# A change to a kernel

A Trainium2 kernel in raw Bass. Each change is traced through the code before it is run; then its result is given, and at the end why.

## The inputs

From the reference program:

~~~python
D_MODEL = 1024
BATCH = 1
SEQ = 512
DEPTH = 2
N_Q_HEADS = 8
N_KV_HEADS = 2
HEAD_DIM = 64
Q_GROUP = N_Q_HEADS // N_KV_HEADS
WINDOW = 128
BLOCK = 128
ROPE_THETA = 500000.0
ROT_DIM = HEAD_DIM // 4
ATTN_WIDTH = N_Q_HEADS * HEAD_DIM
KV_WIDTH = N_KV_HEADS * HEAD_DIM
NEG_INF = -1e30
CONV_WIDTH = D_MODEL // 2
CONV_K = 3
SSM_WIDTH = D_MODEL // 2
SSM_GROUP = 16
SSM_GROUPS = SSM_WIDTH // SSM_GROUP
SSM_STATE = 64
DT_MIN = 1e-3
DT_MAX = 1e-1
N_BRANCH = 3
GATE_WIDTH = N_BRANCH * D_MODEL
FFN_HIDDEN = -(-8 * D_MODEL // (3 * 256)) * 256
NORM_EPS = 1e-6
IN_SIZES = (ATTN_WIDTH, KV_WIDTH, KV_WIDTH, CONV_WIDTH, CONV_WIDTH, CONV_WIDTH, SSM_WIDTH, GATE_WIDTH)
IN_COLS = sum(IN_SIZES)
IN_SPLITS = tuple(int(v) for v in np.cumsum(IN_SIZES)[:-1])
DEPTH_2 = 1
V_DIM = 2 * HEAD_DIM
N_HEADS = D_MODEL // V_DIM
D_QK = 2 * N_HEADS * HEAD_DIM
D_V = N_HEADS * V_DIM
D_CONV = D_MODEL
CONV_WIDTH_2 = 31
D_FF = 4 * D_MODEL
N_BRANCH_2 = 2
N_MOD = 6
Q_BLOCK = 128
def setup_inputs(seed=0):
    out = dict(first_inputs(seed))
    for name, value in second_inputs(seed + 1).items():
        if name != "x":
            out[name + "_2"] = value
    return out
def setup_inputs(seed=0):
    import zlib
    import numpy as np
    out = dict(_drawn_inputs(seed))
    spreads = {}
    factors = {'ssm_a_re': 200.0,
     'lambda_q2_2': 8.0,
     'lambda_k2_2': 8.0,
     'b_gate': 4.754,
     'attn_sinks': 3.469,
     'ssm_a_im': 40.224,
     'ssm_b_re': 55.024,
     'ssm_b_im': 55.296,
     'ssm_c_re': 56.288,
     'ssm_c_im': 55.144,
     'ssm_log_dt': 44.096}
    for name, (base, spread) in spreads.items():
        noise = np.random.default_rng([zlib.crc32(name.encode()), seed]).standard_normal(out[name].shape)
        drawn = base * np.exp(spread * noise) if base else spread * noise
        out[name] = __import__('jax').numpy.asarray(drawn.astype(out[name].dtype))
    for name, factor in factors.items():
        out[name] = (out[name] * factor).astype(out[name].dtype)
    return out
~~~

## The kernel

This version passes the check below. Parts that the changes do not touch are left out, as marked.

~~~python
import concourse.bass as bass
from concourse import mybir
from contextlib import ExitStack, contextmanager
import math
F32 = mybir.dt.float32
F32R = mybir.dt.float32r
ALU = mybir.AluOpType
ACT = mybir.ActivationFunctionType
AX = mybir.AxisListType
P = 128
T = 512
NB = T // P
D = 1024
KD = D // P
# ... lines 15 to 19 left out
NQ, NKV, HD = 8, 2, 64
# ... lines 21 to 24 left out
STEP = 4
# ... lines 26 to 30 left out
TAPS = 31
PAD = TAPS - 1
# ... lines 33 to 38 left out
for _n, _w in (("b_gate", 24), ("conv_w", 12), ("ssm_d", 4), ("a_re", 16),
               ("a_im", 16), ("log_dt", 16), ("sinks", 8)):
    P1[_n] = (_at, _at + _w)
    _at += _w
# ... lines 43 to 45 left out
for _n, _w in (("norm_final", 8), ("c", 8), ("b_ada", 48), ("pre_norm1", 8), ("post_norm1", 8),
               ("conv_b", 8), ("conv_ln_g", 8), ("conv_ln_b", 8), ("conv_b_out", 8), ("head_norm", 1),
               ("pre_norm2", 8), ("post_norm2", 8), ("conv_w", 248), ("lambdas", 256)):
    P2[_n] = (_at, _at + _w)
    _at += _w
NP2 = _at
# ... lines 52 to 58 stand in the diff
NCONST = _at
ROUND = 1.5 * 2.0 ** 23
TWO_PI = 2.0 * math.pi
# ... lines 62 to 64 left out
    def __init__(self, eng, sem, reached=0):
        self.eng, self.sem, self.base, self.k = eng, sem, 0, reached
    def done(self, ins):
        ins.then_inc(self.sem, 1)
        self.k += 1
        self.eng.wait_ge(self.sem, self.base + self.k)
# ... lines 71 to 81 left out
def build(nc, d):
    with ExitStack() as top:
# ... lines 84 to 87 left out
        def sem(name):
            s = top.enter_context(nc.semaphore(name))
            all_sems.append(s)
            return s
# ... lines 92 to 95 left out
        ident = sb(top, "ident", [P, P])
        band = sb(top, "band", [P, 2 * P])
# ... lines 98 to 109 left out
        ps = top.enter_context(nc.psum_tensor("ps", [P, 8, T], F32))
# ... lines 111 to 123 left out
        small_in = sem("small_in")
# ... lines 125 to 151 left out
        before = [0]
        def place(u, turn0):
            return (before[0] + u) % SLOTS, turn0 + (before[0] + u) // SLOTS
        def load_unit(sp, u, src, turn0=0):
# ... lines 156 to 159 left out
            dst = raw[:, s, :].rearrange("p (k n) -> p k n", k=k)
            assert k * n == UNIT
            sp.dma_start(dst, src.rearrange("(k p) n -> p k n", p=P)).then_inc(raw_in[s], 16)
        def round_unit(act, u, turn0=0):
# ... lines 164 to 167 left out
            act.activation(w_hi[:, s, :], raw[:, s, :], ACT.Copy).then_inc(hi_done[s], 1)
# ... lines 169 to 202 left out
        def dve_add_squares(dve, steps, sq, before=0, turn=0):
# ... lines 204 to 208 left out
        def pe_sum(pe, sq, bank, sem_in=None, value=0, n_sq=1):
            if sem_in is not None:
                pe.wait_ge(sem_in, value)
            for n in range(NB):
# ... lines 213 to 216 left out
        def dve_mean(dve, bank, turn, c_mean, width=NB, div=D):
            dve.wait_ge(sums_done, turn + 1)
            c_mean.done(dve.tensor_scalar(rstd[:, 0:width], ps[:, bank, 0:width], 1.0 / div, EPS, ALU.mult, ALU.add))
        def pool_rsqrt(pool, turn, width=NB):
            pool.wait_ge(mean_done, turn + 1)
            pool.tensor_tensor(rstd[:, 0:width], rstd[:, 0:width], neg_half[:, 0:width], ALU.pow).then_inc(rstd_done, 1)
        def pe_spread(pe, src, bank, sem_in, turn):
            pe.wait_ge(sem_in, turn + 1)
            for n in range(NB):
                ins = pe.matmul(ps[:, bank, n * P:(n + 1) * P], src[:, n:n + 1].to_broadcast([P, P]), ident[:, :],
# ... lines 227 to 265 left out
        def act_keep_row(act, row):
            act.wait_ge(spread, 1)
            act.activation(row, ps[:, SPREAD_BANK, :], ACT.Copy).then_inc(row_kept, 1)
        def act_normed(act, tiles, src, h_hi):
            for kt in tiles:
                act.wait_ge(normed, kt + 1)
                act.activation(h_hi[:, kt, :], src[:, kt, :], ACT.Copy).then_inc(h_hi_done, 1)
# ... lines 273 to 329 left out
        ITEMS = [(n, g) for n in range(NB) for g in range(NKV)]
# ... lines 331 to 348 left out
        c7_full = sem("c7_full")
# ... lines 350 to 393 left out
        glu_done = sem("glu_done")
        rope_sin = sem("rope_sin")
        tap_made = sem("tap_made")
# ... lines 397 to 402 stand in the diff
        ada_th = sem("ada_th")
        ada_step = sem("ada_step")
        ada_used = sem("ada_used")
# ... lines 406 to 421 left out
        def mixer1(l, loaded, rounded, following):
# ... lines 423 to 425 left out
            with ExitStack() as st:
# ... lines 427 to 436 left out
                rot = sb(st, "rot", [P, P])
                trow = sb(st, "trow", [P, NC])
                sin_t = sb(st, "sin_t", [P, T])
# ... lines 440 to 445 left out
                cos_t = m[:, 7, :]
# ... lines 447 to 449 left out
                vtok = qkv[:, 6 * T:7 * T].rearrange("p (n c) -> p n c", n=NB)
# ... lines 451 to 466 left out
                pt = trig[:, 1, :].rearrange("p (h b q) -> p h b q", h=4, b=2)
# ... lines 468 to 474 left out
                def emptied(eng, gi):
                    eng.wait_ge(acc_free[gi % 2], gi // 2 + 1)
                with nc.Block() as block:
                    @block.sync
                    def _(sp):
                        if l == 0:
# ... lines 481 to 486 left out
                            for t, n in ((ident, "ident"), (band, "band")):
# ... lines 488 to 490 left out
                        for t, src in ((rot[:, :], d["const"][:, CONST["rot1"][0]:CONST["rot1"][1]]),
                                       (trow[:, :], d["const"][:, CONST["t"][0]:CONST["t"][0] + NC]),
                                       (cos_t, d["const"][:, CONST["cos1"][0]:CONST["cos1"][1]]),
                                       (sin_t[:, :], d["const"][:, CONST["sin1"][0]:CONST["sin1"][1]]),
                                       (bT[:, :, :, :], d["bT"][l, :, :, :, :]), (cT[:, :, :, :], d["cT"][l, :, :, :, :]),
                                       (bS, d["bS"][l, :, :, :])):
                            sp.dma_start(t, src).then_inc(small_in, 16)
# ... lines 498 to 528 left out
                    def _(pe):
                        def rotate(i, src):
                            if i >= 2:
                                pe.wait_ge(c7_free, i - 1)
                            pe.matmul(ps[:, 7 - i % 2, :], rot[:, :], src, start=True, stop=True).then_inc(c7_full, 1)
                        def matrices(ct):
# ... lines 535 to 537 left out
                            for part in range(2):
                                for n in range(STEP - 1):
                                    for j in range(4):
                                        s = 4 * ct + j
                                        pe.matmul(ps[32 * j:32 * j + 32, 6 + part, n * P:(n + 1) * P],
                                                  LAM[STEP - 2 - n][part][:, l, s:s + 1].to_broadcast([P, 32]), ident[:, :],
                                                  start=True, stop=True)
                            pe.wait_ge(c_powers, ct + 1)
                            for j in range(4):
                                r = slice(32 * j, 32 * j + 32)
# ... lines 548 to 553 left out
                        def inputs(ct):
# ... lines 555 to 557 left out
                            for half in range(2):
                                if half:
                                    pe.wait_ge(bu_half, ct + 1)
                                for part in range(2):
                                    for n in range(STEP):
                                        for j in (half, half + 2):
                                            r = slice(32 * j, 32 * j + 32)
# ... lines 565 to 582 left out
                        def scores(a):
# ... lines 584 to 587 left out
                            for hh in range(GROUP):
                                h = GROUP * g + hh
                                r = slice(64 * (h % 2), 64 * (h % 2) + 64)
# ... lines 591 to 594 left out
                        def probs(a):
# ... lines 596 to 599 left out
                            for hh in range(GROUP):
                                for b in range(0 if n else 1, 2):
                                    at = (hh * 2 + b) * P
                                    ins = pe.transpose(ps[:, 6 + at // T, at % T:at % T + P],
                                                       sc[:, hh, b * P:(b + 1) * P], ident[:, :])
                            ins.then_inc(pt_full, 1)
                        def values(a):
                            n, g = ITEMS[a]
                            pe.wait_ge(pt_done, a + 1)
                            for hh in range(GROUP):
                                for b in range(0 if n else 1, 2):
                                    half, tile = hh // 2, hh % 2
                                    r = slice(64 * half, 64 * half + 64)
                                    ins = pe.matmul(ps[r, 6, tile * P:(tile + 1) * P],
                                                    vtok[:, n - 1 + b, 64 * g:64 * g + 64], pt[:, hh, b, :],
                                                    start=b == (0 if n else 1), stop=b == 1)
                            ins.then_inc(o_full, 1)
                        for gi, (name, p) in enumerate(G1):
# ... lines 618 to 626 left out
                            if gi >= 2:
                                emptied(pe, gi - 2)
# ... lines 629 to 681 left out
                            if gi in MATRICES_AT:
                                if MATRICES_AT[gi] == 0:
                                    pe.wait_ge(small_in, 7 * 16)
# ... lines 685 to 687 left out
                            if gi == KV_AT + 2:
                                emptied(pe, KV_AT)
# ... lines 690 to 692 left out
                                for n in range(NB):
                                    ins = pe.transpose(ps[:, 6, n * P:(n + 1) * P], vT[:, n * P:(n + 1) * P], ident[:, :])
                                ins.then_inc(c7_full, 1)
                            if KV_AT + 3 <= gi <= KV_AT + 4:
                                p0 = gi - KV_AT - 3
                                emptied(pe, KV_AT + 1 + p0)
# ... lines 699 to 701 left out
                    def _(act):
# ... lines 703 to 717 left out
                        def take_u(p):
                            full(act, p)
                            act.activation(u[:, 2 * p:2 * p + 2, :].rearrange("p a (n c) -> p a n c", n=STEP),
                                           banks(p).rearrange("p a (c n) -> p a n c", n=STEP), ACT.Copy)\
# ... lines 722 to 743 left out
                        act.activation(trig[:, 0, 0:T].rearrange("p (n c) -> p n c", n=STEP),
                                       ps[:, SPREAD_BANK, :].rearrange("p (c n) -> p n c", n=STEP), ACT.Copy).then_inc(row_kept, 1)
# ... lines 746 to 764 left out
                        def keep_lags(ct):
# ... lines 766 to 768 left out
                            for j in range(4):
                                r = slice(32 * j, 32 * j + 32)
                                ins = act.activation(lags[r, :, r], ps[r, 6, (STEP - 1) * P:STEP * P].rearrange("p (d h) -> p d h", d=STEP),
                                                     ACT.Copy)
# ... lines 773 to 787 left out
                        def pt_copy(a):
# ... lines 789 to 792 left out
                            act.activation(pt[:, :, b0:, :], src[:, :, b0:, :], ACT.Copy).then_inc(pt_done, 1)
                        def o_round(a):
                            n, g = ITEMS[a]
                            act.wait_ge(o_full, a + 1)
                            act.activation(s_hi[:, 2 * g:2 * g + 2, n * P:(n + 1) * P],
                                           ps[:, 6, 0:2 * P].rearrange("p (a q) -> p a q", a=2), ACT.Copy)\
                                .then_inc(o_hi, 1)
                        n_prod = [0]
                        def prod_round(dst, src, scale, wait=True):
# ... lines 802 to 804 left out
                            act.activation(dst, src, ACT.Copy, scale=scale).then_inc(prod_hi, 1)
                        act.wait_ge(h_lo_done, len(rest) + KD)
                        for gi, (name, p) in enumerate(G1):
                            a = gi - ATT_AT
                            two = slice(2 * p, 2 * p + 2)
# ... lines 810 to 837 left out
                            if name == "mx" and p:
                                if p == 1:
                                    full(act, at1[("so", 3)])
                                emptied(act, gi - 1)
                                act_next(act, range(2 * p - 2, 2 * p), next_gain, b_hi, [a_hi_32[:, 4, :]] + MS, lambda kt: None)
                            if name in ("q", "cc", "kv"):
                                full(act, gi)
                                if name == "kv":
                                    act.wait_ge(ssm_y, SSM_TILES)
                                    step.done(act.activation(k[:, 0, :], src[:, 0, :], ACT.Copy))
                                    act.activation(vT, src[:, 1, :], ACT.Copy).then_inc(done, 1)
                                else:
                                    if name == "cc" and p == 1:
                                        emptied(act, at1[("cx", 0)])
                                    act.activation(q[:, two, :] if name == "q" else cc, src, ACT.Copy).then_inc(done, 1)
                            elif name in ("gc", "ga", "gs"):
                                full(act, gi)
                                dst = {"gc": gconv, "ga": ga[:, two, :], "gs": gs[:, two, :]}[name]
                                if name == "gc" and p:
                                    emptied(act, gi - 1)
                                if name == "ga" and p == 0:
                                    act.wait_ge(ssm_x, SSM_TILES)
                                if name == "gs" and p == 0:
                                    act.wait_ge(ssm_y, SSM_TILES)
                                    emptied(act, at1[("co", 3)])
                                    act.wait_ge(ys_done, 4)
                                b = {"ga": 0, "gc": 8, "gs": 16}[name] + 2 * p
                                step.done(act.activation(dst[:, 0, :], src[:, 0, :], ACT.Tanh, scale=0.5,
                                                         bias=bias[:, b:b + 1]))
                                act.activation(dst[:, 1, :], src[:, 1, :], ACT.Tanh, scale=0.5,
                                               bias=bias[:, b + 1:b + 2]).then_inc(done, 1)
                            elif name == "cb":
                                emptied(act, gi)
                                prod_round(s_hi[:, two, :], conv, 1.0, wait=False)
# ... lines 872 to 877 left out
                            elif name == "so":
                                dst = h_hi[:, two, :] if p < 2 else s_hi[:, 2 * p - 4:2 * p - 2, :]
                                prod_round(dst, m[:, two, :], 0.5)
                    @block.vector
                    def _(dve):
# ... lines 883 to 924 left out
                        def input_factors():
# ... lines 926 to 951 left out
                            there = spare[:, 8:8 + STEP - 1, :, :]
                            times([g_powers[:, part, :, :, 1:STEP].rearrange("p l s n -> p n l s") for part in range(2)],
                                  [f.unsqueeze(1).to_broadcast(shape) for f in copies[0:2]],
                                  [powers[:, part, :, :, :] for part in range(2)], [there, tmp[:, 1, :, :, :]])
# ... lines 956 to 1047 left out
                        pr = Count(dve, prod_ready)
# ... lines 1049 to 1057 left out
                        def states(ct):
# ... lines 1059 to 1063 left out
                            sin2, cos2 = (sines_t[:, f, :, :].unsqueeze(1).to_broadcast(wide) for f in range(2))
# ... lines 1065 to 1094 left out
                        def rope_tile(i, src, outs):
                            dve.wait_ge(c7_full, i + 1)
# ... lines 1097 to 1136 left out
                        for gi, (name, p) in enumerate(G1):
                            a = gi - ATT_AT
                            two = slice(2 * p, 2 * p + 2)
# ... lines 1140 to 1158 left out
                            if gi == KV_AT + 3:
                                rope_tile(0, k[:, 0, :], [(k[0:64, 0, :], slice(0, 64)), (k[64:128, 1, :], slice(64, 128))])
                                dve.wait_ge(c7_full, 2)
# ... lines 1162 to 1185 left out
                            elif name in ("ao", "so"):
# ... lines 1187 to 1192 left out
                                else:
                                    pr.done(tt(m[:, two, :], m[:, two, :], gate, ALU.add))
                                    dst = [t[:, two, :] if p < 2 else w[:, 2 * p - 4:2 * p - 2, :]
# ... lines 1196 to 1209 left out
        def ffn1(l, loaded, rounded, following):
# ... lines 1211 to 1226 left out
            with ExitStack() as st:
# ... lines 1228 to 1236 left out
                with nc.Block() as block:
# ... lines 1238 to 1357 left out
                    def _(act):
# ... lines 1359 to 1372 left out
                        def hidden(c, parity):
                            act.wait_ge(up_free, c + 1)
                            hid.done(act.activation(hid_hi[:, parity, :, :], act_in[:, :, :], ACT.Copy))
# ... lines 1376 to 1522 left out
        def ffn2(loaded, rounded):
# ... lines 1524 to 1535 left out
            with ExitStack() as st:
# ... lines 1537 to 1542 left out
                with nc.Block() as block:
                    @block.sync
                    def _(sp):
                        sp.dma_start(par[:, :], d["par2"][:, 0:NP2_COLS]).then_inc(small_in, 16)
                        def load_up(c, u, turn0, i):
                            rows = slice(512 * (i % 2), 512 * (i % 2) + 512)
                            load_unit(sp, u, d["w_ff12"][rows, bass.ds(c * 256, 256)], turn0)
                        def load_down(c, u, turn0, i):
                            cols = slice(512 * i, 512 * i + 512)
# ... lines 1552 to 1649 left out
                    def _(act):
# ... lines 1651 to 1659 left out
                        def chunk(c, u, turn0, parity, whole, start=0):
                            steps = [n for n in range(per)] if whole else [up_at[n] for n in range(ups)]
                            for at, n in enumerate(steps):
                                if at >= start:
                                    round_unit(act, u + at + ahead, turn0)
                                if n == up_at[-1]:
# ... lines 1666 to 1671 left out
                                    hid.done(act.activation(hid_hi[:, parity, :, :], act_in[:, :, :], ACT.Copy))
# ... lines 1673 to 1691 left out
                    def _(dve):
                        step = Count(dve, dve_step)
                        tt, ts, stt = dve.tensor_tensor, dve.tensor_scalar, dve.scalar_tensor_tensor
                        dve.wait_ge(small_in, 16)
# ... lines 1696 to 1760 left out
                        for kt in range(0, KD, 4):
                            ready.done(tt(sums[:, kt:kt + 2, :], sums[:, kt:kt + 2, :], row, ALU.mult))
                            there = ps[:, 2 * (kt // 4):2 * (kt // 4) + 2, :]
                            step.done(tt(there, sums[:, kt + 2:kt + 4, :], row, ALU.mult))
                            xd.done(tt(x[:, kt + 2:kt + 4, :], x[:, kt + 2:kt + 4, :], there, ALU.add))
# ... lines 1766 to 1779 left out
        FIRST_SIDE = TAPS - SIDE_TAPS
# ... lines 1781 to 1783 left out
        ITEMS2 = [(h, n) for h in range(HEADS2) for n in range(NB)]
# ... lines 1785 to 1798 left out
        def mixer2(loaded, rounded, following):
            with ExitStack() as st:
# ... lines 1801 to 1804 left out
                vtok = sb(st, "m_vtok", [P, NB, D])
                pr = sb(st, "m_pr", [P, 2, 2, T])
                pt = sb(st, "m_pt", [P, 2, T])
                par = sb(st, "m_par", [P, NP2_COLS])
                small = sb(st, "m_small", [P, 88])
                ga = sq = ln_tanh = u[:, :, 0:T]
# ... lines 1811 to 1817 stand in the diff
                                                               small[:, 17:18], small[:, 18:22])
                stat = [small[:, 24 + 16 * b:40 + 16 * b] for b in range(2)]
                in_range = small[:, 56:88]
# ... lines 1821 to 1823 left out
                half_w = pr[:, 1, 1, 256:256 + SIDE_TAPS * KD]
# ... lines 1825 to 1830 left out
                def emptied(eng, gi):
                    eng.wait_ge(acc_free[gi % 2], gi // 2 + 1)
                with nc.Block() as block:
                    @block.sync
                    def _(sp):
# ... lines 1836 to 1842 stand in the diff
                            w = {"cv": d["conv_w_out2"], "wo": d["w_o2"]}.get(name, d["w_in2"])
                            c = COL2.get(name, 0) + 256 * p
                            for i in range(2):
# ... lines 1846 to 1859 left out
                    def _(pool):
                        pool_steps, roped = Count(pool, pool_step), Count(pool, rope_done)
                        summed = Count(pool, tap_summed)
                        for un in range(UNITS2 + AHEAD):
                            if un == 0:
                                pool.wait_ge(mean_done, 1)
                                for cols, done in ((slice(NB, 2 * NB), rstd_done), (slice(0, NB), first_root)):
# ... lines 1867 to 1878 left out
                                                                   ALU.add))
                            if un % 2 == 1 and 11 <= un // 2 <= 18:
                                i = un // 2 - 11
# ... lines 1882 to 1890 stand in the diff
                                r = (un - 2 * CV3 - 2) // 2
                                these = slice(16 * r, 16 * r + 16)
                                pool.wait_ge(mean_done, 3 + r)
# ... lines 1894 to 1902 left out
                    def _(pe):
                        for v, sums in enumerate((a_hi_32, a_lo_32)):
                            for n in range(NB):
                                ins = pe.matmul(ps[:, SUM_BANK, NB * v + n:NB * v + n + 1], sums[:, 0, n * P:(n + 1) * P],
                                                ones[:, 0:1], start=True, stop=True)
                        ins.then_inc(sums_done, 1)
                        pe_spread(pe, rstd[:, NB:2 * NB], SPREAD_BANK, rstd_done, 0)
                        h = [(h_hi[:, i, :], h_lo[:, i, :]) for i in range(KD)]
                        def scores(i):
# ... lines 1912 to 1914 left out
                            else:
                                pe.wait_ge(vt_done, 4)
                                pe.wait_ge(rope_done, 16)
                            r = slice(64 * (hd % 2), 64 * (hd % 2) + 64)
# ... lines 1919 to 1923 left out
                        def probs(i):
# ... lines 1925 to 1928 left out
                            for b in range(n + 1):
                                ins = pe.transpose(ps[:, 6, b * P:(b + 1) * P], pr[:, i % 2, 0, b * P:(b + 1) * P], ident[:, :])
                            ins.then_inc(pt_full, 1)
                        def values(i):
# ... lines 1933 to 1938 left out
                            for b in range(n + 1):
                                ins = pe.matmul(ps[:, 7, 0:P], vtok[:, b, hd * P:(hd + 1) * P],
                                                pt[:, i % 2, b * P:(b + 1) * P], start=b == 0, stop=b == n)
# ... lines 1942 to 1949 left out
                        def sum_parts(src, tiles, bank):
                            for n, kt in enumerate(tiles):
                                g = slice(32 * (n % 4), 32 * (n % 4) + 32)
# ... lines 1953 to 1959 left out
                        def head_columns(r, bank):
                            pe.wait_ge(part_kept, 3 + r)
                            for n in range(NB):
                                ins = pe.matmul(ps[:, bank, 4 * n:4 * n + 4], of_parts[2 + r][:, n * P:(n + 1) * P],
                                                ident[:, 0:P:32], start=True, stop=True)
                            ins.then_inc(sums_done, 1)
                        def spread_head(hd):
# ... lines 1967 to 1978 left out
                            for n in range(NB):
                                i = 16 * (hd // 4) + 4 * n + hd % 4
                                ins = pe.matmul(ps[:, bank, n * P:(n + 1) * P],
                                                rstd[:, i:i + 1].to_broadcast([P, P]), ident[:, :], start=True, stop=True)
                            ins.then_inc(spread, 1)
                        for gi, (name, p) in enumerate(G2):
                            if gi >= 2:
                                emptied(pe, gi - 2)
                            outs = [banks(gi)[:, 0, :], banks(gi)[:, 1, :]]
# ... lines 1988 to 1994 stand in the diff
                                    pe.matmul(ps[:, SPREAD_BANK, :], pick.to_broadcast([P, P]), of_parts[0], start=True, stop=True)\
                                        .then_inc(spread, 1)
# ... lines 1997 to 1999 left out
                                if (gi, half) == (LN_AT + 2, 1):
                                    pe.wait_ge(part_kept, 2)
                                    for n in range(NB):
# ... lines 2003 to 2028 left out
                            if gi == 0:
                                pe.wait_ge(first_root, 1)
                                for n in range(NB):
# ... lines 2032 to 2045 stand in the diff
                                if w:
                                    pe.wait_ge(vt_done, w)
                                else:
                                    pe.wait_ge(conv_done, 2 * KD)
                                for o in range(2):
                                    for n in range(NB):
                                        ins = pe.transpose(ps[:, 4 + o, n * P:(n + 1) * P],
                                                           vT[:, 2 * w + o, n * P:(n + 1) * P], ident[:, :])
# ... lines 2054 to 2057 left out
                    def _(act):
# ... lines 2059 to 2072 left out
                        def exps(i):
# ... lines 2074 to 2078 left out
                            for c in range(2):
                                ed.done(act.activation(pr[:, i % 2, c, 0:w], ps[:, 4 + c, 0:w], ACT.Exp, scale=HD ** -0.5,
                                                       bias=stat[i % 2][:, 2 + c:3 + c],
                                                       accum_out=stat[i % 2][:, 4 + c:5 + c]))
                        def pt_copy(i):
# ... lines 2084 to 2086 left out
                            act.activation(pt[:, i % 2, 0:w], ps[:, 6, 0:w], ACT.Copy).then_inc(pt_done, 1)
                        def o_copy(i):
# ... lines 2089 to 2092 left out
                            act.activation(att[:, hd, n * P:(n + 1) * P], ps[:, 7, 0:P], ACT.Copy).then_inc(o_hi, 1)
                        ed, lt = Count(act, exps_done), Count(act, ln_th)
                        n_prod = [0]
                        def prod_round(dst, src, scale):
                            n_prod[0] += 1
                            act.wait_ge(prod_ready, n_prod[0])
                            act.activation(dst, src, ACT.Copy, scale=scale).then_inc(prod_hi, 1)
                        for gi, (name, p) in enumerate(G2):
                            two = slice(2 * p, 2 * p + 2)
# ... lines 2102 to 2126 left out
                            for half in range(HALVES):
                                if (gi, half) in KEEP_AT:
# ... lines 2129 to 2132 left out
                                    act.activation(of_parts[n], ps[:, bank, :], ACT.Copy).then_inc(part_kept, 1)
# ... lines 2134 to 2154 left out
                            if name == "ua":
                                if p:
                                    act.wait_ge(glu_done, p)
                                act.activation(glu_a, src, ACT.Copy).then_inc(done, 1)
                            elif name == "ub":
                                act.activation(glu_b, src, ACT.Tanh, scale=0.5).then_inc(done, 1)
# ... lines 2161 to 2167 stand in the diff
                                act.activation(vT[:, two, :], src, ACT.Copy).then_inc(done, 1)
                            elif name in ("gc", "ga"):
                                if name == "ga" and p == 0:
                                    act.wait_ge(prod_ready, KD)
                                act.activation((gc if name == "gc" else ga)[:, two, :], src, ACT.Tanh, scale=0.5)\
                                    .then_inc(done, 1)
                            elif name == "wo":
                                act.activation(att[:, two, :], src, ACT.Copy).then_inc(done, 1)
                                emptied(act, gi)
                                for t in (2 * p, 2 * p + 1):
                                    act.activation(conv[:, t, :], att[:, t, :], ACT.Square).then_inc(squares, 1)
                            if 17 <= gi <= 20:
                                w = gi - 17
                                act.wait_ge(vt_full, w + 1)
                                dst = vtok[:, :, 2 * w * P:(2 * w + 2) * P].rearrange("p n (o c) -> p o n c", o=2)
                                for o in range(2):
                                    ins = act.activation(dst[:, o, :, :], ps[:, 4 + o, :].rearrange("p (n c) -> p n c", n=NB),
                                                         ACT.Copy)
                                    if o == 0:
# ... lines 2187 to 2193 left out
                    def _(dve):
                        step = Count(dve, dve_step)
                        tt, ts, stt = dve.tensor_tensor, dve.tensor_scalar, dve.scalar_tensor_tensor
                        step.done(dve.tensor_reduce(pick, ident[:, 0:P:32], AX.X, ALU.add))
# ... lines 2198 to 2202 left out
                        first, second = rstd[:, 0:NB], rstd[:, NB:2 * NB]
                        step.done(ts(rstd[:, 0:2 * NB], ps[:, SUM_BANK, 0:2 * NB], 1.0 / D, None, ALU.mult))
# ... lines 2205 to 2208 left out
                        for kt in range(KD + 1):
                            if kt < KD:
                                nd.done(stt(sq[:, kt, :], x[:, kt, :], gain1[:, kt:kt + 1], ps[:, SPREAD_BANK, :],
                                            ALU.mult, ALU.mult))
                            if kt:
# ... lines 2214 to 2220 stand in the diff
                        pd = Count(dve, par_dve)
                        pd.done(dve.tensor_reduce(lam_t[:, 0:2], prod, AX.X, ALU.add))
# ... lines 2223 to 2227 left out
                        Count(dve, half_w_done).done(ts(half_w, taps_w[:, KD * FIRST_SIDE:KD * TAPS], 0.5, None, ALU.mult))
# ... lines 2229 to 2236 left out
                        def taps(half):
# ... lines 2238 to 2240 left out
                            for j in range(first, last):
                                w = taps_w[:, KD * j + kt:KD * j + kt + 1]
# ... lines 2243 to 2253 left out
                        def maxima(i):
# ... lines 2255 to 2259 left out
                            mask = band[:, P:2 * P].unsqueeze(1).to_broadcast([P, 2, P])
                            step.done(tt(diag, diag, mask, ALU.add))
                            step.done(dve.tensor_reduce(s[:, 0:2], ps[:, 4:6, 0:w], AX.X, ALU.max))
                            sm.done(ts(s[:, 2:4], s[:, 0:2], -(HD ** -0.5), None, ALU.mult))
                        def combine(i):
# ... lines 2265 to 2270 left out
                            p1, p2 = pr[:, i % 2, 0, 0:w], pr[:, i % 2, 1, 0:w]
# ... lines 2272 to 2280 left out
                        rs = Count(dve, rope_sin)
                        gd, ct = Count(dve, glu_done), Count(dve, centred)
                        lr, hdn = Count(dve, ln_ready), Count(dve, heads_done)
                        def head_means(r, bank):
                            these = slice(16 * r, 16 * r + 16)
# ... lines 2286 to 2290 left out
                        def head_roots(r):
                            these = slice(16 * r, 16 * r + 16)
                            dve.wait_ge(rstd_done, 3 + r)
                            Count(dve, rstd_kept, r).done(tt(rstd[:, these], rstd[:, these], in_range[:, these], ALU.mult))
                        def head_normed(hd):
                            dve.wait_ge(spread, 3 + hd + 1)
                            hdn.done(stt(ga[:, hd, :], ga[:, hd, :], head_gain, ps[:, HEAD_BANK[hd], :], ALU.mult, ALU.mult))
                        for gi, (name, p) in enumerate(G2):
                            two = slice(2 * p, 2 * p + 2)
                            src = banks(gi)
                            if CONV_AT <= gi < CONV_AT + 16:
                                taps(gi - CONV_AT)
                            if gi == LN_AT:
                                dve.wait_ge(spread, 2)
                                for kt in range(KD):
                                    ct.done(tt(conv[:, kt, :], conv[:, kt, :], ps[:, SPREAD_BANK, :], ALU.subtract))
                            if gi == LN_AT + 2:
# ... lines 2308 to 2318 stand in the diff
                                        maxima(i)
                                    if 1 <= i <= len(ITEMS2):
                                        combine(i - 1)
# ... lines 2322 to 2345 left out
                                if (gi, half) in HEADS_AT:
                                    if HEADS_AT[gi, half] == 0:
                                        dve.wait_ge(prod_lo, KD)
                                        emptied(dve, at2[("ga", 2)])
                                        emptied(dve, at2[("ga", 3)])
                                    hd = HEADS_AT[gi, half]
                                    dve.wait_ge(o_hi, NB * (hd + 1))
# ... lines 2353 to 2355 left out
                            if name == "ub":
                                emptied(dve, gi - 1)
                                emptied(dve, gi)
                                gd.done(stt(u[:, two, PAD:], glu_b, 1.0, glu_a, ALU.add, ALU.mult))
                            if name == "cv":
                                full(dve, gi)
                                emptied(dve, at2[("gc", p)])
                                for o in range(2):
# ... lines 2364 to 2370 left out
                                    if o:
                                        ins.then_inc(acc_free[gi % 2], 1)
                                        emptied(dve, gi)
# ... lines 2374 to 2404 left out
def _consts():
    import numpy as np
    c = np.zeros((P, NCONST), np.float32)
    def put(name, a):
        c[:, CONST[name][0]:CONST[name][1]] = a
    put("ident", np.eye(P))
    i = np.arange(P)[:, None]
    j = np.arange(2 * P)[None, :]
    delta = i + P - j
    put("band", np.where((delta >= 0) & (delta < P), 0.0, -1e30))
    put("t", np.broadcast_to(np.arange(T, dtype=np.float32), (P, T)))
    pos = np.arange(T, dtype=np.float32)
    for n, rot, theta in ((1, HD // 4, 500000.0), (2, HD, 10000.0)):
        half = rot // 2
        inv = (np.float32(theta) ** (-np.arange(0, rot, 2, dtype=np.float32) / np.float32(rot))).astype(np.float32)
        ang = (pos[None, :] * inv[:, None]).astype(np.float32).astype(np.float64)
        cos, sin = np.ones((P, T)), np.zeros((P, T))
        r = np.zeros((P, P))
        for p in range(P):
            e = p % HD
            if e < rot:
                cos[p], sin[p] = np.cos(ang[e % half]), np.sin(ang[e % half])
                if e < half:
                    r[p + half, p] = -1.0
# ... lines 2429 to 2436 stand in the diff
    f = {n: np.asarray(a) for n, a in v.items()}
    par1 = []
    sinks = f["attn_sinks"].reshape(DEPTH, NKV, 2, 2).transpose(0, 1, 3, 2).reshape(DEPTH, NQ)
    for l in range(DEPTH):
        by_state = [np.ascontiguousarray(f[n][l].reshape(16, 2, 64).transpose(1, 2, 0)).reshape(P, 16)
                    for n in ("ssm_a_re", "ssm_a_im")]
        dt = np.broadcast_to(f["ssm_log_dt"][l].reshape(16, 2).T[:, None, :], (2, 64, 16)).reshape(P, 16)
        par1.append(np.concatenate([
            _cols(f["b_gate"][l]), _cols(f["conv_w"][l]),
            _cols(f["ssm_d"][l]), *by_state, dt, np.broadcast_to(sinks[l], (P, NQ))], axis=1))
    bT = np.zeros((DEPTH, 4, 2, 16, 2, 4, 2, 64), np.float32)
    cT = np.zeros((DEPTH, 2, 64, 2, 4, 4, 2, 16), np.float32)
    bS = np.zeros((DEPTH, 2, 64, 2, 4, 4, 2, 16), np.float32)
# ... lines 2450 to 2457 left out
    lambdas = np.concatenate([s2[n] for n in ("lambda_q1", "lambda_k1", "lambda_q2", "lambda_k2")])
    par2 = np.concatenate([
# ... lines 2460 to 2463 left out
        np.broadcast_to(lambdas, (P, 256))], axis=1)
    ins = {"xT": f["x"][0].T, "par1": np.stack(par1), "par2": par2, "const": _consts(),
           "bT": bT.reshape(DEPTH, P, 2, 4, P), "cT": cT.reshape(DEPTH, P, 2, 4, P),
           "bS": bS.reshape(DEPTH, P, 2, 4 * P),
           "gains": np.concatenate([_cols(f[n][l]) for n in ("norm_mix", "norm_ffn") for l in range(DEPTH)], axis=1)}
    for n in ("w_in", "w_attn_o", "w_conv_o", "w_ssm_glu", "w_ssm_o", "w_mix_o", "w_ffn_in", "w_ffn_out"):
        ins[n] = f[n]
    for n in ("w_ada", "w_in", "conv_w_out", "w_o", "w_ff1", "w_ff2"):
        ins[n + "2"] = s2[n]
    return {n: np.ascontiguousarray(a) for n, a in ins.items()}
def kernel(**inputs):
    import numpy as np
# ... lines 2476 to 2485 left out
    return np.ascontiguousarray(r.results[0]["out_0_dram"].T)[None]
~~~

## The check

Each version is built for the chip and then run in the instruction-level simulator with its race detector on. The run must end, and the outputs must be finite and agree with the reference within bounds. A version can fail by a data race, a semaphore race, a deadlock, NaN or inf, wrong values, a read of memory that it has not written, or a refusal by the build. The simulator fills memory that was never written with NaN and refuses most reads of bytes that still belong to an earlier tile. The race detector takes semaphore waits and drains, with what follows from them, as order. Queue order serves between TensorE's matmuls and transposes, except in the row-tile case below; on another engine it does not order a compute instruction's write after an earlier compute instruction's read, whatever the distance. It also counts as data races, when nothing orders them, two engines on one PSUM bank and 32-partition quadrant, reads included; two matmuls from different row tiles of one tiling mode into one bank and quadrant; and two Pool instructions in which different Q7 cores both read or both write the same 16 partitions, the cores being counted from each operand's start partition. A wait on an engine's compute instruction covers its earlier compute instructions. Most reads of SBUF or PSUM bytes last written under another tensor's name are refused, padding included.

## Change 1, to the kernel above

~~~diff
--- before.py
+++ after.py
@@ -52,7 +52,7 @@
 NP2_COLS = P2["conv_w"][0]
 CONST = {}
 _at = 0
-for _n, _w in (("ident", 128), ("rot1", 128), ("rot2", 128), ("band", 256), ("t", 512), ("cos1", 512), ("sin1", 512),
+for _n, _w in (("ident", 128), ("rot1", 128), ("band", 256), ("t", 512), ("cos1", 512), ("sin1", 512),
                ("cos2", 512), ("sin2", 512)):
     CONST[_n] = (_at, _at + _w)
     _at += _w
@@ -397,6 +397,7 @@
         tap_summed = sem("tap_summed")
         half_w_done = sem("half_w_done")
         rope_done = sem("rope_done")
+        swapped = [sem(f"swapped{b}") for b in range(4)]
         pool_step = sem("pool_step")
         ada_par = sem("ada_par")
         ada_in = [sem(f"ada_in{k}") for k in range(2)]
@@ -1811,7 +1812,8 @@
                 vT = gc
                 att = x
                 cos_t, sin_t = pr[:, 0, 0, :], pr[:, 0, 1, :]
-                rot, taps_w = pr[:, 1, 0, 0:P], pr[:, 1, 1, 0:TAPS * KD]
+                taps_w = pr[:, 1, 1, 0:TAPS * KD]
+                other_half = [vtok[:, b, :].rearrange("p (o t) -> p o t", o=2) for b in range(NB)]
                 tmp, lambdas = pt[:, 0, :], pt[:, 1, 0:4 * HD]
                 glu_a, glu_b = q[:, 0:2, :], q[:, 2:4, :]
                 gain1, gain_post, neg_lam, head_gain, lam_t = (small[:, 0:8], small[:, 8:16], small[:, 16:17],
@@ -1836,7 +1838,7 @@
                         sp.dma_start(par[:, :], d["par2"][:, 0:NP2_COLS]).then_inc(small_in, 16)
                         for t, n in ((taps_w, "conv_w"), (lambdas, "lambdas")):
                             sp.dma_start(t, d["par2"][:, P2[n][0]:P2[n][1]]).then_inc(small_in, 16)
-                        for t, n in ((rot, "rot2"), (cos_t, "cos2"), (sin_t, "sin2")):
+                        for t, n in ((cos_t, "cos2"), (sin_t, "sin2")):
                             sp.dma_start(t, d["const"][:, CONST[n][0]:CONST[n][1]]).then_inc(small_in, 16)
                         def group(gi):
                             name, p = G2[gi]
@@ -1882,9 +1884,10 @@
                                 dst = (q if i < 4 else k)[:, 2 * (i % 4):2 * (i % 4) + 2, :]
                                 emptied(pool, 8 + i)
                                 for o in range(2):
+                                    pool_steps.done(pool.tensor_tensor(dst[:, o, :], dst[:, o, :], cos_t, ALU.mult))
                                     pool.wait_ge(rope_sin, 2 * i + o + 1)
-                                    pool_steps.done(pool.tensor_tensor(dst[:, o, :], dst[:, o, :], cos_t, ALU.mult))
-                                    roped.done(pool.tensor_tensor(dst[:, o, :], dst[:, o, :], pt[:, o, :], ALU.add))
+                                    roped.done(pool.tensor_tensor(dst[:, o, :], dst[:, o, :], other_half[i % NB][:, o, :],
+                                                                  ALU.add))
                             if un == 2 * (LN_AT + 3) + 1:
                                 pool_rsqrt(pool, 1)
                             if un in (2 * CV3 + 2, 2 * CV3 + 4):
@@ -1988,7 +1991,6 @@
                             for half in range(HALVES):
                                 if (gi, half) == (LN_AT, 0):
                                     pe.wait_ge(conv_done, 16)
-                                    pe.wait_ge(rope_sin, 16)
                                     sum_parts(conv, range(KD), SUM_BANK)
                                 if (gi, half) == (LN_AT, 2):
                                     pe.wait_ge(part_kept, 1)
@@ -2032,14 +2034,6 @@
                                     ins = pe.matmul(ps[:, FIRST_BANK, n * P:(n + 1) * P],
                                                     rstd[:, n:n + 1].to_broadcast([P, P]), ident[:, :], start=True, stop=True)
                                 ins.then_inc(first_spread, 1)
-                            if 9 <= gi <= 16:
-                                src = (q if gi < 13 else k)[:, 2 * ((gi - 9) % 4):2 * ((gi - 9) % 4) + 2, :]
-                                emptied(pe, gi - 1)
-                                if gi > 9:
-                                    pe.wait_ge(rope_sin, 2 * (gi - 9))
-                                for o in range(2):
-                                    ins = pe.matmul(ps[:, 6 + o, :], rot, src[:, o, :], start=True, stop=True)
-                                ins.then_inc(c7_full, 1)
                             if 17 <= gi <= 20:
                                 w = gi - 17
                                 emptied(pe, gi - 1)
@@ -2161,7 +2155,17 @@
                             elif name in ("q", "k"):
                                 if name == "q" and p == 0:
                                     act.wait_ge(glu_done, 4)
-                                act.activation((q if name == "q" else k)[:, two, :], src, ACT.Copy).then_inc(done, 1)
+                                dst = (q if name == "q" else k)[:, two, :]
+                                act.activation(dst, src, ACT.Copy).then_inc(done, 1)
+                                i = p + (0 if name == "q" else 4)
+                                if i >= NB:
+                                    act.wait_ge(rope_done, 2 * (i - NB) + 2)
+                                emptied(act, gi)
+                                for a in range(2):
+                                    for b in range(2):
+                                        there, here = (slice(64 * a + 32 * c, 64 * a + 32 * c + 32) for c in (b, 1 - b))
+                                        act.dma_start(other_half[i % NB][there, :, :], dst[here, :, :])\
+                                            .then_inc(swapped[i % NB], 16)
                             elif name == "v":
                                 if p == 2:
                                     act.wait_ge(conv_done, 2 * KD)
@@ -2214,7 +2218,7 @@
                                 dve.wait_ge(h_hi_done, kt)
                                 stt(h_lo[:, kt - 1, :], sq[:, kt - 1, :], mod[:, kt - 1:kt], h_hi[:, kt - 1, :].bitcast(F32),
                                     ALU.add, ALU.subtract).then_inc(h_lo_done, 1)
-                        dve.wait_ge(small_in, 96)
+                        dve.wait_ge(small_in, 80)
                         lam = lambdas.rearrange("p (a b c) -> p a b c", a=2, b=2)
                         prod = tmp[:, 0:2 * HD].rearrange("p (a c) -> p a c", a=2)
                         step.done(tt(prod, lam[:, :, 0, :], lam[:, :, 1, :], ALU.mult))
@@ -2308,11 +2312,10 @@
                                 dve_mean(dve, SUM_BANK, 1, cm, div=1.0)
                                 dve.wait_ge(spread, 3)
                             if 10 <= gi <= 17:
-                                dve.wait_ge(c7_full, gi - 9)
+                                b = (gi - 10) % NB
+                                dve.wait_ge(swapped[b], 64 * ((gi - 10) // NB + 1))
                                 for o in range(2):
-                                    if gi > 10:
-                                        dve.wait_ge(rope_done, 2 * (gi - 11) + o + 1)
-                                    rs.done(tt(pt[:, o, :], ps[:, 6 + o, :], sin_t, ALU.mult))
+                                    rs.done(tt(other_half[b][:, o, :], other_half[b][:, o, :], sin_t, ALU.mult))
                             for half in range(HALVES):
                                 for i in STEPS_AT.get((gi, half), []):
                                     if i < len(ITEMS2):
@@ -2429,8 +2432,12 @@
                 else:
                     r[p - half, p] = 1.0
         put(f"cos{n}", cos)
-        put(f"sin{n}", sin)
-        put(f"rot{n}", r)
+        if n == 1:
+            put("sin1", sin)
+            put("rot1", r)
+        else:
+            sign = np.where(np.arange(P) % HD < HD // 2, -1.0, 1.0)
+            put("sin2", sin * sign[:, None])
     return c
 def _lay_out(v):
     import numpy as np
~~~

### Trace

1. Hunks in order. (a) `CONST` loses `rot2`. (b) Four semaphores `swapped[b]` are added. (c) mixer2 drops `rot`; `other_half[b]` views `vtok[:, b, :]` as [P, 2, 512]. (d) SP drops one small DMA. (e) Pool's `dst*cos_t` moves ahead of the `rope_sin` wait; its add now reads `other_half[i % NB]` instead of `pt`. (f) PE drops `pe.wait_ge(rope_sin, 16)`. (g) PE drops the rotation matmuls into banks 6 and 7. (h) ACT copies q/k, waits `emptied(act, gi)`, and starts four 32-partition DMAs into `other_half`. (i) The `small_in` wait goes from 96 to 80. (j) DVE waits `swapped[b]` and multiplies `other_half[b]` by `sin_t` in place. (k) `sin2` gets a sign and `rot2` is not emitted.

2. Constants. The names put are ident, band, t, cos1, sin1, rot1, cos2 and sin2, and these match `CONST`. For e < 32 the old matrix had `r[p + half, p] = -1.0`, so output p is minus input p+32, and for e >= 32 it is plus input p-32. The new sign is -1 for `p % 64 < 32` and +1 otherwise. The arithmetic matches. Only the loop variable `n` picks the branch, and `rot1` keeps `r`.

3. The `small_in` count. mixer2's printed transfers are par, conv_w, lambdas, cos2 and sin2: 5 × 16 = 80. The wait of 80 is the full total, so no partial count is accepted.

4. The DMA geometry. For a = 0, b = 0, `there` is 0:32 and `here` is 32:64; for b = 1 it is the reverse; a = 1 covers 64:128 the same way. The four transfers fill all 128 partitions of a [P, 2, 512] slot. Source and destination are both in SBUF, partitions stay in dim 0, and the ACT queue is one of the HWDGE issuers. The dtypes of q, k and vtok rest partly on left-out lines. vtok's declaration takes the default, so nothing printed suggests a cast.

5. The `swapped` counts. i = 0 and i = 4 both use slot 0. The first use reaches 64 and DVE at gi = 10 waits 64; the second reaches 128 and DVE at gi = 14 waits 128. Could the second set's increments fill the first wait? ACT at i = 4 first executes `act.wait_ge(rope_done, 2)`. That follows Pool's add, which follows DVE's `rope_sin`, which follows the wait of 64. The semaphore order is closed by that chain. The last trip, i = 7, waits `rope_done` 8 and reuses slot 3, which i = 3 has finished.

6. The DMA's read of q against its producer. ACT writes `dst` with `.then_inc(done, 1)` and then waits `emptied(act, gi)`. For gi = 8 this is `acc_free[0] >= 5`, so its own copy has completed before the DMA starts. That read-after-write holds.

7. The DMA's read of q against the next writer. Pool, for i = 0 at un = 23, executes `emptied(pool, 8)` and then at once `tensor_tensor(dst[:, 0, :], dst[:, 0, :], cos_t, ALU.mult)`, writing q tile 0 on all 128 partitions. Meanwhile the four ACT-issued DMAs read `dst[here, :, :]`, tile 0 included. What orders the write after the read? `emptied(pool, 8)` passes on ACT's copy, the very event that lets ACT start the DMAs. The only record of DMA completion is `swapped[0]`, and only DVE waits on it. Pool hears of it through `rope_sin`, which now stands after the multiply.

8. Could the unit pipeline supply the order? Pool's un = 23 needs the high half of unit 23, rounded by ACT. That rounding may sit after the DMA start in ACT's program. By the Trainium skill's page on DMA, only the full semaphore increment shows that a transfer has finished; issuing one is no completion, and later ACT work does not imply it. The lines 1867 to 1878 are left out. The printed PE part has lost its `rope_sin` waits, so slot recycling through PE carries no DVE progress for this group either. No printed chain leads from `swapped[0]` to the first multiply.

9. Is the second tile different? For o = 1, Pool has already waited `rope_sin` 2i + 1, which DVE raises only after all 64 increments. Tile 1 is therefore ordered. The unordered pair is tile 0 of every i from 0 to 7, a middle trip such as i = 3 (un = 29, `emptied(pool, 11)`) included. Where the multiply lands early, the swapped half would also carry already-scaled values.

10. vtok's second life. ACT at gi = 17 waits `vt_full` 1 and writes `vtok[:, :, 0:256]`, that is columns 0 to 255 of all four slots. Pool's i = 7 add at un = 37 reads `other_half[3][:, 0, :]`, columns 0 to 511 of slot 3. PE's transpose before `vt_full` waits `emptied(pe, 16)` and `conv_done` 16, neither of which is a Pool add. ACT's own last rope wait is `rope_done` 8, covering i = 0 to 3 only. The wait on `rope_done` 16 is in PE's `scores`, later. The printed lines leave Pool's reads for late i unordered with ACT's overwrite: a second hazard of the same kind.

11. Deadlock. ACT at group 12 needs `rope_done` 2, from Pool at un = 23 and DVE at gi = 10, whose `swapped[0]` comes from ACT group 8. Unit 23 belongs to group 11, so its rounding precedes group 12 in ACT's program. Each later trip shifts by one group. No cycle is visible.

12. Weighing. Counts, signs and slot reuse inside the rotation hold. The first fault met is Pool's in-place cosine multiply of q tile 0 against the ACT-queue DMAs still reading it, present on every trip. The vtok overwrite at group 17 would come later. The forecast is a reported data race.

Verdict before the run: it fails with a data race (chance of passing: 4 in 100).

### Result

The version failed with a data race.

~~~text
RaceCondition: Single-core race (core 0)
WRITE(sb_b_hi_32) without proper synchronization with prior op READ(sb_b_hi_32) that updates swapped0 to 16, but this WRITE only waited on swapped0 >= 0. The prior op is SDMA packets on HWDGE queue of Activation (qActDynamicHW) engines 0,1,2,3,4,5,6,7,8,9,10,11,12,13,14,15 (#4 on engine 0).
Prior Instruction I-15892 : ACT DMACopy wait:S[acc_free0]>=5 out=[dt.float32@sb_m_vtok_set:[[4096, 32], [1, 1024]]] in=[dt.float32@sb_b_hi_32_set+131072:[[4096, 32], [1, 1024]]] queue=qActDynamicHW mode=Copy oob_is_err=True cce_op=AluOpType.bypass single_packet=False ant_dge_precooked=False  update:S[swapped0]+=16
Current Instruction I-13078 :  PL TensorTensor wait:S[acc_free0]>=5 out=[dt.float32@sb_b_hi_32_set:[[4096, 128], [1, 512]]] in=[dt.float32@sb_b_hi_32_set:[[4096, 128], [1, 512]], dt.float32@sb_m_pr_set:[[2048, 128], [1, 512]]] op=AluOpType.mult  update:S[pool_step]++1
~~~

## Trying a fix

Step 7 found it: Pool's cosine multiply waits `acc_free0` >= 5 but only `swapped0` >= 0, while the ACT DMACopy still reads `sb_b_hi_32`. Pool must wait for all 64 increments. Step 10's `vtok` overwrite also needs `rope_done` 16; starting at group 18 puts unit 37's rounding before that wait.

~~~diff
--- before.py
+++ after.py
@@ -1884,4 +1884,5 @@
                                 dst = (q if i < 4 else k)[:, 2 * (i % 4):2 * (i % 4) + 2, :]
                                 emptied(pool, 8 + i)
+                                pool.wait_ge(swapped[i % NB], 64 * (i // NB + 1))
                                 for o in range(2):
                                     pool_steps.done(pool.tensor_tensor(dst[:, o, :], dst[:, o, :], cos_t, ALU.mult))
@@ -2181,6 +2182,7 @@
                                 for t in (2 * p, 2 * p + 1):
                                     act.activation(conv[:, t, :], att[:, t, :], ACT.Square).then_inc(squares, 1)
-                            if 17 <= gi <= 20:
-                                w = gi - 17
+                            if gi == 18:
+                                act.wait_ge(rope_done, 16)
+                            for w in {18: (0,), 19: (1,), 20: (2, 3)}.get(gi, ()):
                                 act.wait_ge(vt_full, w + 1)
                                 dst = vtok[:, :, 2 * w * P:(2 * w + 2) * P].rearrange("p n (o c) -> p o n c", o=2)
~~~

Pool now starts each multiply after all four transfers, and `rope_done` 16 puts every scratch access before the `vtok` copies. Second-trip increments of `swapped` follow Pool's first wait through `rope_done`. At group 20 ACT releases `vt_done` 3 before it waits `vt_full` 4, so PE can go on. The left-out end of the copy loop, likely just its increments, and hidden waits on group order are the main remaining risk. Chance of passing: 80 in 100.

The patched version passed the check.

The run confirms that the two added orders and the moved copies suffice in the check; the patched version was not run on a chip. It cures the race and keeps each tile's multiply free of DVE's sine product of that tile. Restoring the `rope_sin` wait ahead of the multiply could carry the order too. It gives up copying in group 17. Unit 37's rounding and `vt_done` 3 were guessed from left-out lines; no hunk is proven alone.

## Why change 1 failed

By the Trainium skill's DMA page, only the full semaphore increment shows completion. Before the change `rope_sin` stood ahead of Pool's multiply, and the rotation's reader was a PE matmul whose `c7_full` DVE awaited. Without such order a chip could swap already scaled values; no run here shows that outcome. For `vtok` the rule is that ACT's overwrite must follow Pool's last read; no run reported that fault.

The trace in hindsight. Step 7 decided it, and the message confirms its pair. Recounted, 80 for `small_in`, 64 and 128 for `swapped`, un = 23, 29 and 37, and `rope_done` 2 and 8 hold. Step 8 rested on left-out Pool lines 1867 to 1878; the message settles that they supply no order for i = 0, the only trip it names. Step 4 leaned on unprinted dtypes; the message shows float32 for both sides of the transfer. Step 10's hazard was not run by itself: the patched version closes it with `rope_done` 16, so its pass does not show whether the check would have reported it. Step 11's freedom from deadlock was not run to the end in the failing version; the patched version ends, with a different order in groups 17 to 20.

To carry over. Where DMAs read a buffer that an engine then updates in place, check that the update follows the DMAs' full completion count, by the engine's own wait or through another engine's semaphore; a semaphore that merely allowed the DMAs to start does not give that.
